# A change to a kernel

A Trainium2 kernel in Tile. Each change is traced through the code before it is run; then its result is given, and at the end why.

## The inputs

From the reference program:

~~~python
D_MODEL = 1024
BATCH = 1
SEQ = 1024
DEPTH = 1
N_ATT_HEADS = 4
ATT_DK = 64
ATT_DV = 2 * ATT_DK
ATT_QK_W = N_ATT_HEADS * 2 * ATT_DK
ATT_V_W = N_ATT_HEADS * ATT_DV
Q_BLOCK = 128
CHUNK = 128
SGU_GROUPS = 4
SGU_GROUP_DIM = 128
SGU_W = SGU_GROUPS * SGU_GROUP_DIM
IN_W = 2 * ATT_QK_W + ATT_V_W + 2 * SGU_W
BRANCH_W = ATT_V_W + SGU_W
N_EXPERTS = 16
CAP_FACTOR = 2
D_FF_EXPERT = 2048
EPS = 1e-6
kernel_name = "hybrid_diffattn_sgu_ec_moe_encoder"
_drawn_inputs = setup_inputs
def setup_inputs(seed: int = 0) -> dict:
    key = jax.random.key(seed)
    ks = jax.random.split(key, 24)
    f32 = jnp.float32
    L, D = DEPTH, D_MODEL
    nrm = lambda k, shape, scale: jax.random.normal(k, shape, f32) * scale
    return {
        "x": jax.random.normal(ks[0], (BATCH, SEQ, D), f32),
        "norm_mix_g": 1.0 + nrm(ks[1], (L, D), 0.02),
        "w_in": nrm(ks[2], (L, D, IN_W), D ** -0.5),
        "w_gate": nrm(ks[3], (L, D, 2 * D), D ** -0.5),
        "b_gate": nrm(ks[4], (L, 2 * D), 0.02),
        "lam_q1": nrm(ks[5], (L, ATT_DK), 0.1),
        "lam_k1": nrm(ks[6], (L, ATT_DK), 0.1),
        "lam_q2": nrm(ks[7], (L, ATT_DK), 0.1),
        "lam_k2": nrm(ks[8], (L, ATT_DK), 0.1),
        "subln_g": 1.0 + nrm(ks[9], (L, ATT_DV), 0.02),
        "sgu_ln_g": 1.0 + nrm(ks[10], (L, SGU_W), 0.02),
        "sgu_ln_b": nrm(ks[11], (L, SGU_W), 0.02),
        "sgu_w": nrm(ks[12], (L, SGU_GROUPS, CHUNK, CHUNK), CHUNK ** -0.5),
        "sgu_b": 1.0 + nrm(ks[13], (L, SGU_GROUPS, CHUNK), 0.02),
        "w_branch": nrm(ks[14], (L, BRANCH_W, D), (BRANCH_W // 2) ** -0.5),
        "w_out": nrm(ks[15], (L, D, D), D ** -0.5),
        "norm_ffn_g": 1.0 + nrm(ks[16], (L, D), 0.02),
        "w_router": nrm(ks[17], (L, D, N_EXPERTS), D ** -0.5),
        "w_e_gate": nrm(ks[18], (L, N_EXPERTS, D, D_FF_EXPERT), D ** -0.5),
        "w_e_up": nrm(ks[19], (L, N_EXPERTS, D, D_FF_EXPERT), D ** -0.5),
        "w_e_down": nrm(ks[20], (L, N_EXPERTS, D_FF_EXPERT, D), D_FF_EXPERT ** -0.5),
        "final_norm_g": 1.0 + nrm(ks[21], (D,), 0.02),
    }
def setup_inputs(seed=0):
    import zlib
    import numpy as np
    out = dict(_drawn_inputs(seed))
    spreads = {}
    factors = {'b_gate': 8.0,
     'lam_q1': 8.0,
     'lam_k2': 3.091,
     'subln_g': 5.011,
     'sgu_ln_g': 6.726,
     'sgu_ln_b': 7.367,
     'sgu_b': 7.644,
     'norm_ffn_g': 4.49,
     'final_norm_g': 2.749}
    for name, (base, spread) in spreads.items():
        noise = np.random.default_rng([zlib.crc32(name.encode()), seed]).standard_normal(out[name].shape)
        drawn = base * np.exp(spread * noise) if base else spread * noise
        out[name] = __import__('jax').numpy.asarray(drawn.astype(out[name].dtype))
    for name, factor in factors.items():
        out[name] = (out[name] * factor).astype(out[name].dtype)
    return out
~~~

## The kernel

This version passes the check below.

~~~python
import math
from contextlib import ExitStack
import concourse.bass as bass
import concourse.tile as tile
from concourse import mybir
from concourse._compat import with_exitstack
F32 = mybir.dt.float32
F32R = mybir.dt.float32r
BF = mybir.dt.bfloat16
I32 = mybir.dt.int32
AF = mybir.ActivationFunctionType
OP = mybir.AluOpType
AX = mybir.AxisListType
S, D = 1024, 1024
H = 4
E, CAP = 16, 128
EPS = 1e-6
LAMBDA_INIT = 0.2
NSLOT = 30
NEXTRA = 16
POOLC = 512
PU, PS_, PG, PV, PQK, PBS, PBA, PO = 0, 4, 8, 24, 28, 36, 40, 44
NPRE = 52
def slope(h):
    return 2.0 ** (-8.0 * (h + 1) / H)
def f32(ap):
    return ap.bitcast(F32)
@with_exitstack
def block_kernel(ctx, tc, x, wpre, wexp, cols, rows, sguw, out):
    nc = tc.nc
    ctx.enter_context(tc.manual_schedule())
    cst = ctx.enter_context(tc.tile_pool(name="cst", bufs=1))
    big = ctx.enter_context(tc.tile_pool(name="big", bufs=1))
    sml = ctx.enter_context(tc.tile_pool(name="sml", bufs=2))
    ext = ExitStack()
    extra = {"pool": ext.enter_context(tc.tile_pool(name="ext0", bufs=1))}
    psp = ctx.enter_context(tc.tile_pool(name="psp", bufs=1, space=bass.MemoryType.PSUM))
    drm = ctx.enter_context(tc.tile_pool(name="drm", bufs=1, space=bass.MemoryType.DRAM))
    def slot(shape, dt, name):
        return big.tile(shape, dt, name=name, tag="s", bufs=NSLOT)
    def slot2(shape, dt, name):
        return extra["pool"].tile(shape, dt, name=name, tag="s2", bufs=NEXTRA)
    def pbig(name, shape=(128, 1024)):
        return psp.tile(list(shape), F32, name=name, tag="P", bufs=3)
    def psml(name, shape=(128, 512)):
        return psp.tile(list(shape), F32, name=name, tag="t", bufs=2)
    mm = nc.tensor.matmul
    raw, hi, lo = {}, {}, {}
    state = {"load": 0, "split": 0, "live2": 0}
    where = {0: False, 1: False}
    NPIECE = NPRE + E * 48
    order, place = [], {}
    for j in range(E * 4 + 1):
        if j < E * 4:
            place["gu", j] = NPRE + len(order)
            order += [j * 12 + k for k in range(8)]
        if j > 0:
            place["down", j - 1] = NPRE + len(order)
            order += [(j - 1) * 12 + 8 + k for k in range(4)]
    def load(i):
        in2 = i >= NPRE and state["live2"] < NEXTRA
        state["live2"] += in2
        where[i] = in2
        t = (slot2 if in2 else slot)([128, 1024], F32, "raw")
        src = wpre[i] if i < NPRE else wexp[order[i - NPRE]]
        nc.sync.dma_start(t, src)
        raw[i] = t
    def split(i):
        h = slot([128, 1024], F32R, "whi")
        l = slot([128, 1024], F32R, "wlo")
        r = raw.pop(i)
        nc.scalar.activation(h, r, AF.Copy)
        nc.vector.tensor_sub(l, r, f32(h))
        hi[i], lo[i] = h, l
        state["live2"] -= where.pop(i)
    def advance(i, sa, ra, end=NPIECE):
        while state["load"] <= min(i + ra, end - 1):
            load(state["load"])
            state["load"] += 1
        while state["split"] <= min(i + sa, end - 1):
            split(state["split"])
            state["split"] += 1
    def stream(i, sa, room):
        while state["split"] <= min(i + sa, NPIECE - 1):
            if state["load"] == state["split"]:
                load(state["load"])
                state["load"] += 1
            split(state["split"])
            state["split"] += 1
        while state["load"] < NPIECE and state["load"] - state["split"] + 2 * (state["split"] - i) < room:
            load(state["load"])
            state["load"] += 1
    def take(i):
        return hi.pop(i), lo.pop(i)
    colt = cst.tile([128, 33 + 128], F32, name="colt")
    nc.gpsimd.dma_start(colt, cols)
    g_mix, b_gate, g_sub, g_ffn = colt[:, 0:8], colt[:, 8:24], colt[:, 24:25], colt[:, 25:33]
    w_r = colt[:, 33:161].rearrange("p (k e) -> p k e", k=8)
    ramp = cst.tile([128, 128], F32, name="ramp")
    nc.gpsimd.iota(ramp, pattern=[[1, 128]], base=0, channel_multiplier=-1,
                   allow_small_or_imprecise_dtypes=True)
    ident = cst.tile([128, 128], F32, name="ident")
    nc.vector.tensor_scalar(ident, ramp, 0.0, None, op0=OP.is_equal)
    tri = cst.tile([128, 128], BF, name="tri")
    nc.vector.tensor_scalar(tri, ramp, 0.0, None, op0=OP.is_ge)
    ones_b = cst.tile([128, 128], BF, name="ones_b")
    nc.vector.memset(ones_b, 1.0)
    ones_f = cst.tile([128, 128], F32, name="ones_f")
    nc.vector.memset(ones_f, 1.0)
    slots_f = cst.tile([128, 128], F32, name="slots_f")
    nc.gpsimd.iota(slots_f, pattern=[[1, 128]], base=1, channel_multiplier=0,
                   allow_small_or_imprecise_dtypes=True)
    tabs = cst.tile([128, 1920], F32, name="tabs")
    nc.gpsimd.iota(tabs, pattern=[[1, 1920]], base=-896, channel_multiplier=-1,
                   allow_small_or_imprecise_dtypes=True)
    stat = cst.tile([128, 8, 8], F32, name="stat")
    acc_d = drm.tile([S, D], F32, name="acc_d")
    h2_d = drm.tile([S, D], F32, name="h2_d")
    gate_d = drm.tile([16, 128, 1024], F32, name="gate_d")
    stk_d = drm.tile([15, 128, 1024], F32R, name="stk_d")
    def bcast_row(t, lo_, n):
        nc.gpsimd.dma_start(t, bass.AP(tensor=rows.tensor, offset=rows.offset + lo_, ap=[[0, 128], [1, n]]))
    def rstd_of(dst, ssq, n, eng=None):
        nc.vector.tensor_scalar(dst, ssq, 1.0 / n, EPS, op0=OP.mult, op1=OP.add)
        nc.vector.reciprocal(dst, dst)
        nc.scalar.activation(dst, dst, AF.Sqrt)
    xt = []
    for t in range(8):
        v = slot([128, 1024], F32, "x")
        nc.sync.dma_start(v, x[t * 128:(t + 1) * 128, :])
        xt.append(v)
        if t == 3:
            load(0)
            load(1)
            state["load"] = 2
    hT = [(slot2([128, 1024], F32R, "hTh"), slot2([128, 1024], F32R, "hTl")) for _ in range(8)]
    def norm_x(n):
        for t in range(4 * n, 4 * n + 4):
            j = slot([128, 1024], F32, "junk")
            nc.scalar.activation(j, xt[t], AF.Square, accum_out=stat[:, 0, t:t + 1])
            rstd_of(stat[:, 1, t:t + 1], stat[:, 0, t:t + 1], D)
            nc.vector.tensor_scalar(xt[t], xt[t], stat[:, 1, t:t + 1], None, op0=OP.mult)
    def turn_x(n):
        for k in range(8):
            p = psml("pT") if k % 2 else pbig("pTb", (128, 512))
            for j in range(4):
                nc.tensor.transpose(p[:, j * 128:(j + 1) * 128], xt[4 * n + j][:, k * 128:(k + 1) * 128], ident)
            h_, l_ = hT[k][0][:, n * 512:(n + 1) * 512], hT[k][1][:, n * 512:(n + 1) * 512]
            nc.scalar.activation(h_, p, AF.Copy, scale=g_mix[:, k:k + 1])
            nc.vector.scalar_tensor_tensor(l_, p, g_mix[:, k:k + 1], f32(h_), op0=OP.mult, op1=OP.subtract)
    def gemm_t(p, w, rh, halves=(0, 1), cut=lambda w, k: w[:, k * 128:(k + 1) * 128], nk=8):
        wh, wl = w
        for ns in (halves if isinstance(halves[0], tuple) else (halves,)):
            for k in range(nk):
                rhh, rhl = rh[k]
                for a, b, first, last in ((wh, rhh, k == 0, False), (wh, rhl, False, False),
                                          (wl, rhh, False, k == nk - 1)):
                    for n in ns:
                        mm(p[:, n * 512:(n + 1) * 512], cut(a, k), b[:, n * 512:(n + 1) * 512],
                           start=first, stop=last)
    def gemm_n(p, lhs, ws):
        for k in range(8):
            lh, ll = lhs(k)
            wh, wl = ws[k // 2]
            wh, wl = wh[:, (k % 2) * 512:(k % 2 + 1) * 512], wl[:, (k % 2) * 512:(k % 2 + 1) * 512]
            mm(p, lh, wh, start=(k == 0), stop=False)
            mm(p, lh, wl, start=False, stop=False)
            mm(p, ll, wh, start=False, stop=(k == 7))
    SA, RA = 2, 5
    norm_x(0)
    turn_x(0)
    advance(PU, 1, 1)
    w0, w1 = take(PU), take(PU + 1)
    pu0, pu1 = pbig("pu"), pbig("pu")
    gemm_t(pu0, w0, hT, halves=(0,))
    norm_x(1)
    gemm_t(pu1, w1, hT, halves=(0,))
    turn_x(1)
    lng = slot([128, 2, 512], F32, "lng")
    bcast_row(lng, 0, 1024)
    sgub = slot([128, 768], F32, "sgub")
    bcast_row(sgub, 1024, 768)
    swt = slot([128, 4, 128], F32, "swt")
    nc.gpsimd.dma_start(swt, sguw)
    uT = []
    for b in range(4):
        if b < 2:
            p = (pu0, pu1)[b]
            gemm_t(p, (w0, w1)[b], hT, halves=(1,))
        else:
            advance(PU + b, SA, RA)
            p = pbig("pu")
            gemm_t(p, take(PU + b), hT)
        u = slot([128, 1024], F32, "uT")
        nc.scalar.activation(u, p, AF.Gelu)
        uT.append(u)
    xt = w0 = w1 = None
    def col_tok(t):
        return lambda k: (hT[k][0][:, t * 128:(t + 1) * 128], hT[k][1][:, t * 128:(t + 1) * 128])
    advance(PS_, 3, 5)
    ws = [take(PS_ + j) for j in range(4)]
    sn = []
    for tp in range(4):
        p = pbig("psn")
        v = slot([128, 2, 512], F32, "sn")
        for j in range(2):
            t = 2 * tp + j
            gemm_n(p[:, j * 512:(j + 1) * 512], col_tok(t), ws)
            nc.scalar.activation(v[:, j], p[:, j * 512:(j + 1) * 512], AF.Gelu, accum_out=stat[:, 2, t:t + 1])
            nc.vector.tensor_scalar(stat[:, 3, t:t + 1], stat[:, 2, t:t + 1], -1.0 / 512, None, op0=OP.mult)
            nc.vector.tensor_scalar(v[:, j], v[:, j], stat[:, 3, t:t + 1], None, op0=OP.add)
            jk = slot([128, 512], F32, "junk")
            nc.scalar.activation(jk, v[:, j], AF.Square, accum_out=stat[:, 4, t:t + 1])
        sn.append(v)
    ws = None
    rstd_of(stat[:, 5, :], stat[:, 4, :], 512)
    for t in range(8):
        v = sn[t // 2][:, t % 2]
        nc.vector.scalar_tensor_tensor(v, v, stat[:, 5, t:t + 1], lng[:, 0], op0=OP.mult, op1=OP.mult)
        nc.vector.tensor_add(v, v, lng[:, 1])
    nc.scalar.activation(tabs, tabs, AF.Abs)
    nc.scalar.activation(tabs, tabs, AF.Copy, scale=-1.0)
    lam = cst.tile([128, 4], F32, name="lam")
    lj = cst.tile([128, 64], F32, name="lj")
    for j in range(2):
        o = 512 + 128 * j
        nc.vector.scalar_tensor_tensor(lj, sgub[:, o:o + 64], 1.0, sgub[:, o + 64:o + 128], op0=OP.mult,
                                       op1=OP.mult, accum_out=lam[:, j:j + 1])
    def gate_block(b):
        advance(PG + b, SA, RA)
        p = pbig("pg")
        gemm_t(p, take(PG + b), hT)
        g = slot([128, 1024], F32, "gst")
        nc.scalar.activation(g, p, AF.Sigmoid, bias=b_gate[:, b:b + 1])
        nc.gpsimd.dma_start(gate_d[b], g)
    for b in range(2):
        gate_block(b)
    bT = uT
    for g in range(4):
        p = pbig("pz")
        for c in range(8):
            mm(p[:, c * 128:(c + 1) * 128], sn[c // 2][:, c % 2, g * 128:(g + 1) * 128], swt[:, g, :],
               start=True, stop=True)
        z = slot([128, 8, 128], F32, "z")
        nc.vector.tensor_tensor(z, p.rearrange("p (c t) -> p c t", c=8),
                                sgub[:, None, g * 128:(g + 1) * 128].to_broadcast([128, 8, 128]), op=OP.add)
        nc.vector.tensor_mul(uT[g], uT[g], z.rearrange("p c t -> p (c t)"))
    for b in range(2, 16):
        gate_block(b)
    nc.scalar.activation(lam[:, 0:2], lam[:, 0:2], AF.Exp)
    nc.vector.tensor_sub(lam[:, 2:3], lam[:, 1:2], lam[:, 0:1])
    nc.vector.tensor_scalar(lam[:, 2:3], lam[:, 2:3], -LAMBDA_INIT, None, op0=OP.add)
    advance(PV, 3, 5)
    ws = [take(PV + j) for j in range(4)]
    vv = [(slot([128, 8, 128], F32R, "vh"), slot([128, 8, 128], F32R, "vl")) for _ in range(H)]
    for tp in range(4):
        p = pbig("pv")
        for j in range(2):
            gemm_n(p[:, j * 512:(j + 1) * 512], col_tok(2 * tp + j), ws)
        pr = p.rearrange("p (a h d) -> p a h d", a=2, h=H)
        for h, (vh, vl) in enumerate(vv):
            nc.scalar.activation(vh[:, 2 * tp:2 * tp + 2], pr[:, :, h], AF.Copy)
            nc.vector.tensor_sub(vl[:, 2 * tp:2 * tp + 2], pr[:, :, h], f32(vh[:, 2 * tp:2 * tp + 2]))
    ws = None
    stk = {}
    for h in range(H):
        Q = [slot([128, 1024], F32R, f"Q{c}") for c in range(2)]
        K = [slot([128, 1024], F32R, f"K{c}") for c in range(2)]
        LQ = slot([128, 1024], F32R, "LQ")
        LK = slot([128, 1024], F32R, "LK")
        for j, (dst, lw, sc) in enumerate(((Q, LQ, 0.125 / slope(h)), (K, LK, 1.0))):
            advance(PQK + 2 * h + j, 1, 3, PBS)
            p = pbig("pqk")
            gemm_t(p, take(PQK + 2 * h + j), hT)
            for c in range(2):
                r, o = slice(64 * c, 64 * c + 64), slice(64 - 64 * c, 128 - 64 * c)
                nc.scalar.activation(dst[c][r], p[r], AF.Copy, scale=sc)
                nc.vector.scalar_tensor_tensor(lw[r], p[r], sc, f32(dst[c][r]), op0=OP.mult, op1=OP.subtract)
                nc.gpsimd.dma_start(dst[c][o], dst[c][r] if j == 0 else lw[r])
        st = [Q[0], Q[1], K[0], K[1], LQ]
        if h >= 1:
            for j in range(5):
                nc.gpsimd.dma_start(stk_d[(h - 1) * 5 + j], st[j])
        else:
            stk[h] = st
    hT = None
    ext.close()
    att = ExitStack()
    attp = att.enter_context(tc.tile_pool(name="attp", bufs=1))
    oT = []
    steps = [(h, qt) for h in range(H) for qt in range(8)]
    PR, AA, AT, ZZ = {}, {}, {}, {}
    ssq = cst.tile([128, 32], F32, name="ssq")
    zall = cst.tile([128, 2, 32], F32, name="zall")
    def scores(i):
        h, qt = steps[i]
        Q0, Q1, K0, K1, LQ = stk[h]
        PR[i] = []
        for c, (Qc, Kc) in enumerate(((Q0, K0), (Q1, K1))):
            p = pbig("pS")
            r = slice(64 * c, 64 * c + 64)
            qs = slice(qt * 128, qt * 128 + 128)
            for n in range(2):
                ns = slice(n * 512, n * 512 + 512)
                mm(p[:, ns], Qc[:, qs], Kc[:, ns], start=True, stop=False)
                mm(p[:, ns], LQ[r, qs], Kc[r, ns], start=False, stop=True)
            PR[i].append(p)
        if qt == 7:
            stk.pop(h)
    def biasmax(i, c):
        h, qt = steps[i]
        if c == 0:
            ZZ[i] = sml.tile([128, 8], F32, name="zz", bufs=4)
        s = slot([128, 1024], F32, "sc")
        nc.vector.tensor_tensor_reduce(s, PR[i][c], tabs[:, 896 - qt * 128:1920 - qt * 128], -slope(h), 3.0e38,
                                       op0=OP.add, op1=OP.min, accum_out=ZZ[i][:, c:c + 1])
        PR[i][c] = s
    def expo(i, c):
        s = PR[i][c]
        nc.scalar.activation(s, s, AF.Exp, bias=ZZ[i][:, c:c + 1], scale=-1.0, accum_out=zall[:, c, i:i + 1])
    def weight(i):
        zz = ZZ.pop(i)
        p0, p1 = PR.pop(i)
        nc.vector.reciprocal(zz[:, 2:3], zall[:, 1, i:i + 1])
        nc.vector.scalar_tensor_tensor(zz[:, 3:4], zz[:, 2:3], zall[:, 0, i:i + 1], lam[:, 2:3], op0=OP.mult,
                                       op1=OP.mult)
        a, b = slice(0, POOLC), slice(POOLC, 1024)
        nc.gpsimd.tensor_tensor(p1[:, a], p1[:, a], zz[:, 3:4].to_broadcast([128, POOLC]), op=OP.mult)
        nc.gpsimd.tensor_tensor(p0[:, a], p0[:, a], p1[:, a], op=OP.add)
        nc.vector.scalar_tensor_tensor(p0[:, b], p1[:, b], zz[:, 3:4], p0[:, b], op0=OP.mult, op1=OP.add)
        AA[i] = p0
    def turn(i):
        a = AA[i]
        p = pbig("pA", (128, 8, 128))
        for k in range(8):
            nc.tensor.transpose(p[:, k, :], a[:, k * 128:(k + 1) * 128], ident)
        AA[i] = p
    def a_hi(i):
        qt = steps[i][1]
        if qt % 4 == 0:
            AT[0] = attp.tile([128, 8, 512], F32R, name="aTh", bufs=2)
            AT[1] = attp.tile([128, 8, 512], F32R, name="aTl", bufs=2)
        q4 = (qt % 4) * 128
        nc.scalar.activation(AT[0][:, :, q4:q4 + 128], AA[i], AF.Copy)
    def a_lo(i):
        h, qt = steps[i]
        q4 = (qt % 4) * 128
        nc.vector.tensor_sub(AT[1][:, :, q4:q4 + 128], AA.pop(i), f32(AT[0][:, :, q4:q4 + 128]))
        if qt % 4 == 3:
            for part in range(4):
                todo.append((h, qt // 4, AT[0], AT[1], part))
    todo = []
    OA = {}
    def av():
        if not todo:
            return
        h, g, th, tl, part = todo.pop(0)
        if part == 0:
            if g == 0:
                oT.append(slot([128, 1024], F32, "oT"))
            OA[0] = psml("pO")
        p = OA[0]
        vh, vl = vv[h]
        for k in range(2 * part, 2 * part + 2):
            mm(p, vh[:, k, :], th[:, k, :], start=(k == 0), stop=False)
            mm(p, vl[:, k, :], th[:, k, :], start=False, stop=False)
            mm(p, vh[:, k, :], tl[:, k, :], start=False, stop=(k == 7))
        if part == 3:
            nc.scalar.activation(oT[h][:, g * 512:g * 512 + 512], p, AF.Copy)
    n = len(steps)
    for i in range(-1, n + 6):
        if i + 1 < n:
            h, qt = steps[i + 1]
            if h < 3 and qt < 5:
                stk.setdefault(h + 1, []).append(slot([128, 1024], F32R, f"ST{qt}"))
                nc.gpsimd.dma_start(stk[h + 1][qt], stk_d[h * 5 + qt])
            if (h, qt) == (3, 4):
                advance(PBS - 1, 0, 3)
            scores(i + 1)
        if 0 < i <= n:
            turn(i - 1)
            a_hi(i - 1)
        av()
        if i + 1 < n:
            biasmax(i + 1, 0)
            expo(i + 1, 0)
        if 0 <= i < n:
            weight(i)
        if i + 1 < n:
            biasmax(i + 1, 1)
            expo(i + 1, 1)
        if 0 < i <= n:
            a_lo(i - 1)
    vv = None
    att.close()
    moe = ExitStack()
    extra["pool"] = moe.enter_context(tc.tile_pool(name="ext1", bufs=1))
    bhl = []
    for g in range(4):
        bh, bl = slot([128, 1024], F32R, "bh"), slot([128, 1024], F32R, "bl")
        nc.scalar.activation(bh, bT[g], AF.Copy)
        nc.vector.tensor_sub(bl, bT[g], f32(bh))
        bhl.append((bh, bl))
    bT = uT = None
    g_sub8 = cst.tile([128, 1], F32, name="g_sub8")
    nc.vector.tensor_scalar(g_sub8, g_sub, 1.0 - LAMBDA_INIT, None, op0=OP.mult)
    ahl = []
    def sumsq():
        p2 = psml("pq", (128, 32))
        for h in range(H):
            sq = slot([128, 1024], F32, "sq")
            nc.scalar.activation(sq, oT[h], AF.Square)
            for j in range(8):
                mm(p2[:, h * 8 + j:h * 8 + j + 1], sq[:, j * 128:(j + 1) * 128], ones_f[:, 0:1], start=True,
                   stop=True)
        zinv = cst.tile([128, 32], F32, name="zinv")
        nc.vector.reciprocal(zinv, zall[:, 0])
        nc.vector.tensor_tensor(ssq, p2, zinv, op=OP.mult)
        nc.vector.tensor_mul(ssq, ssq, zinv)
        rstd_of(ssq, ssq, 128)
        nc.vector.tensor_mul(ssq, ssq, zinv)
    def subln(h):
        ah, al = slot([128, 1024], F32R, "ah"), slot([128, 1024], F32R, "al")
        sq = slot([128, 1024], F32, "sq")
        p = pbig("pss")
        for j in range(8):
            nc.tensor.transpose(p[:, j * 128:(j + 1) * 128], ssq[:, h * 8 + j:h * 8 + j + 1].to_broadcast([128, 128]),
                                ident)
        nc.vector.scalar_tensor_tensor(sq, oT[h], g_sub8, p, op0=OP.mult, op1=OP.mult)
        nc.scalar.activation(ah, sq, AF.Copy)
        nc.vector.tensor_sub(al, sq, f32(ah))
        ahl.append((ah, al))
    def gate_in(b):
        g = slot([128, 1024], F32, "gin")
        nc.sync.dma_start(g, gate_d[b])
        return g
    mx = []
    for dt in range(8):
        if dt % 2 == 0:
            advance(PBS + dt // 2, SA, RA)
            w = take(PBS + dt // 2)
        m = gate_in(8 + dt)
        p = pbig("pys")
        gemm_t(p, w, bhl, nk=4, cut=lambda w, k, o=(dt % 2) * 512: w[:, o + k * 128:o + (k + 1) * 128])
        nc.vector.tensor_mul(m, m, p)
        mx.append(m)
        if dt == 1:
            sumsq()
        if 3 <= dt < 7:
            subln(dt - 3)
    oT = bhl = None
    mT = [(slot2([128, 8, 128], F32R, "mh"), slot2([128, 8, 128], F32R, "ml")) for _ in range(8)]
    state["live2"] = 16
    for dt in range(8):
        if dt % 2 == 0:
            advance(PBA + dt // 2, SA, RA)
            w = take(PBA + dt // 2)
        ga = gate_in(dt)
        p = pbig("pya")
        gemm_t(p, w, ahl, nk=4, cut=lambda w, k, o=(dt % 2) * 512: w[:, o + k * 128:o + (k + 1) * 128])
        nc.vector.tensor_mul(ga, ga, p)
        nc.vector.tensor_add(ga, ga, mx[dt])
        mx[dt] = None
        for t, (mh, ml) in enumerate(mT):
            nc.scalar.activation(mh[:, dt, :], ga[:, t * 128:(t + 1) * 128], AF.Copy)
            nc.vector.tensor_sub(ml[:, dt, :], ga[:, t * 128:(t + 1) * 128], f32(mh[:, dt, :]))
    ahl = None
    gfb = slot([128, 1024], F32, "gfb")
    bcast_row(gfb, 1792, 1024)
    wr = cst.tile([128, 8, 16], F32, name="wr")
    nc.vector.tensor_tensor(wr, w_r, g_ffn[:, :, None].to_broadcast([128, 8, 16]), op=OP.mult)
    advance(PO, 7, 7)
    wo = [take(PO + k) for k in range(8)]
    def prefetch(n):
        for _ in range(n):
            load(state["load"])
            state["load"] += 1
    aff = cst.tile([128, 8, 16], F32, name="aff")
    theta = cst.tile([16, 1], F32, name="theta")
    def sort_steps(t):
        pt = psml("paT", (16, 128))
        nc.tensor.transpose(pt, aff[:, t, :], ident)
        cur = sml.tile([16, 128], F32, name="row", bufs=2)
        nc.vector.tensor_scalar(cur, pt, 1.0 if t == 0 else -1.0, None, op0=OP.mult)
        dst = sml.tile([16, 128], F32, name="srt", bufs=4)
        for r in range(16):
            yield
            nc.vector.max(dst[:, 8 * r:8 * r + 8], cur)
            if r < 15:
                yield
                nx = sml.tile([16, 128], F32, name="srw", bufs=4)
                nc.vector.match_replace(nx, dst[:, 8 * r:8 * r + 8], cur, -3.0e38)
                cur = nx
        SRT[t] = dst
    def merge_steps(t):
        m = sml.tile([16, 128], F32, name="bit", bufs=4)
        yield
        nc.vector.scalar_tensor_tensor(m, SRT.pop(t), -1.0, SRT.pop("top"), op0=OP.mult, op1=OP.max)
        d = 64 if t < 7 else 0
        while d:
            nx = sml.tile([16, 128], F32, name="bit", bufs=4)
            a = m.rearrange("p (b two d) -> p b two d", two=2, d=d)
            b = nx.rearrange("p (b two d) -> p b two d", two=2, d=d)
            yield
            nc.vector.tensor_tensor(b[:, :, 0], a[:, :, 0], a[:, :, 1], op=OP.max)
            yield
            nc.vector.tensor_tensor(b[:, :, 1], a[:, :, 0], a[:, :, 1], op=OP.min)
            m = nx
            d //= 2
        SRT["top"] = m
    SRT = {}
    def weave(*gens):
        gens = list(gens)
        while gens:
            for g in list(gens):
                if next(g, gens) is gens:
                    gens.remove(g)
    def some(g, n):
        for _ in range(n):
            next(g, None)
    X2, RS = {}, {}
    def out_mm(t, hooks):
        xr = slot([128, 1024], F32, "xr")
        nc.sync.dma_start(xr, x[t * 128:(t + 1) * 128, :])
        p = pbig("po")
        mh, ml = mT[t]
        for k in range(8):
            if k in hooks:
                hooks[k]()
            wh, wl = wo[k]
            for a, b, f, l in ((mh, wh, k == 0, False), (mh, wl, False, False), (ml, wh, False, k == 7)):
                for n in range(2):
                    mm(p[:, n * 512:(n + 1) * 512], a[:, k, :], b[:, n * 512:(n + 1) * 512], start=f, stop=l)
        state["live2"] -= 2
        prefetch(2)
        X2[t] = xr, p
    def add_x(t):
        xr, p = X2[t]
        nc.vector.tensor_add(xr, xr, p)
        nc.gpsimd.dma_start(acc_d[t * 128:t * 128 + 128, :], xr)
        X2[t] = xr
    RT = {}
    def route_a(t):
        xr = X2[t]
        xT = slot([128, 8, 128], F32, "xT")
        pt = pbig("pxT", (128, 8, 128))
        for k in range(8):
            nc.tensor.transpose(pt[:, k, :], xr[:, k * 128:(k + 1) * 128], ident)
        h2 = slot([128, 1024], F32, "h2")
        rs = sml.tile([128, 8], F32, name="rs", bufs=3)
        nc.scalar.activation(h2, xr, AF.Square, accum_out=rs[:, 0:1])
        nc.scalar.activation(xT, pt, AF.Copy)
        rstd_of(rs[:, 1:2], rs[:, 0:1], D)
        nc.gpsimd.tensor_tensor(h2, xr, rs[:, 1:2].to_broadcast([128, 1024]), op=OP.mult)
        nc.gpsimd.tensor_tensor(h2, h2, gfb, op=OP.mult)
        nc.gpsimd.dma_start(h2_d[t * 128:t * 128 + 128, :], h2)
        RT[t] = xT, rs
    def route_b(t):
        xT, rs = RT.pop(t)
        pl = psml("pl", (128, 16))
        for k in range(8):
            mm(pl, xT[:, k, :], wr[:, k, :], start=(k == 0), stop=(k == 7))
        nc.vector.tensor_reduce(rs[:, 2:3], pl, axis=AX.X, op=OP.max)
        nc.vector.scalar_tensor_tensor(rs[:, 3:4], rs[:, 2:3], -1.0, rs[:, 1:2], op0=OP.mult, op1=OP.mult)
        nc.scalar.activation(aff[:, t, :], pl, AF.Exp, bias=rs[:, 3:4], scale=rs[:, 1:2], accum_out=rs[:, 4:5])
        nc.vector.reciprocal(rs[:, 5:6], rs[:, 4:5])
        nc.vector.tensor_scalar(aff[:, t, :], aff[:, t, :], rs[:, 5:6], None, op0=OP.mult)
    sorts = {}
    def start_sort(t):
        sorts[t] = sort_steps(t)
        some(sorts[t], 1)
        if t == 1:
            SRT["top"] = SRT.pop(0)
    for t in range(8):
        hooks = {}
        if t >= 2:
            hooks[1] = lambda: start_sort(t - 2)
        if t >= 1:
            hooks[4] = lambda: route_a(t - 1)
        out_mm(t, hooks)
        if t >= 2:
            weave(*([sorts.pop(t - 2)] + ([merge_steps(t - 3)] if t >= 4 else [])))
        if t >= 1:
            route_b(t - 1)
        add_x(t)
    start_sort(6)
    route_a(7)
    s6, m5 = sorts.pop(6), merge_steps(5)
    for _ in range(8):
        some(s6, 1)
        some(m5, 1)
    route_b(7)
    some(s6, 2)
    some(m5, 2)
    start_sort(7)
    weave(s6, m5, sorts.pop(7))
    weave(merge_steps(6))
    weave(merge_steps(7))
    nc.vector.tensor_reduce(theta, SRT["top"], axis=AX.X, op=OP.min)
    mT = wo = None
    prefetch(18)
    pth = psml("pth", (128, 16))
    nc.tensor.transpose(pth, theta.to_broadcast([16, 128]), ident[:16, :16])
    thb = cst.tile([128, 16], F32, name="thb")
    nc.vector.tensor_copy(thb, pth)
    thbb = thb[:, None, :].to_broadcast([128, 8, 16])
    gt = cst.tile([128, 8, 16], BF, name="gt")
    eq = cst.tile([128, 8, 16], BF, name="eq")
    nc.vector.tensor_tensor(eq, aff, thbb, op=OP.is_equal)
    nc.vector.tensor_tensor(gt, aff, thbb, op=OP.is_gt)
    def prefix(p, m, last):
        mm(p, tri, m, start=True, stop=False)
        for t in range(1, 8):
            mm(p[:, t:, :], ones_b, m[:, t - 1:t, :].to_broadcast([128, 8 - t, 16]), start=False,
               stop=last and t == 7)
    pc = psml("pc", (128, 8, 16))
    prefix(pc, eq, False)
    for t in range(8):
        mm(pc, ones_b, gt[:, t:t + 1, :].to_broadcast([128, 8, 16]), start=False, stop=(t == 7))
    sel = cst.tile([128, 8, 16], BF, name="sel")
    nc.vector.scalar_tensor_tensor(sel, pc, float(CAP), eq, op0=OP.is_le, op1=OP.mult)
    nc.vector.tensor_add(sel, sel, gt)
    pc2 = psml("pc2", (128, 8, 16))
    prefix(pc2, sel, True)
    slotm = cst.tile([128, 8, 16], F32, name="slotm")
    nc.vector.tensor_tensor(slotm, pc2, sel, op=OP.mult)
    aux = cst.tile([128, 8, 16, 5], BF, name="aux")
    tmp = cst.tile([128, 8, 16], F32, name="auxt")
    nc.gpsimd.iota(aux[:, :, :, 0], pattern=[[1, 8], [0, 16]], base=0, channel_multiplier=0,
                   allow_small_or_imprecise_dtypes=True)
    nc.gpsimd.iota(aux[:, :, :, 1], pattern=[[0, 8], [0, 16]], base=0, channel_multiplier=1,
                   allow_small_or_imprecise_dtypes=True)
    nc.vector.tensor_copy(aux[:, :, :, 2], aff)
    nc.vector.tensor_tensor(tmp, aff, aux[:, :, :, 2], op=OP.subtract)
    nc.vector.tensor_copy(aux[:, :, :, 3], tmp)
    nc.vector.tensor_tensor(aux[:, :, :, 4], tmp, aux[:, :, :, 3], op=OP.subtract)
    IDX, GV, XS, XT, HT, GU = {}, {}, {}, {}, {}, {}
    def prep(e):
        oh = slot([128, 8, 128], BF, "oh")
        nc.vector.tensor_tensor(oh, slots_f[:, None, :].to_broadcast([128, 8, 128]),
                                slotm[:, :, e:e + 1].to_broadcast([128, 8, 128]), op=OP.is_equal)
        pa = psml("pa", (128, 8))
        for t in range(8):
            mm(pa[:, 0:5], oh[:, t, :], aux[:, t, e, :], start=(t == 0), stop=(t == 7))
        ax = sml.tile([128, 8], F32, name="ax", bufs=3)
        nc.vector.tensor_copy(ax[:, 0:5], pa[:, 0:5])
        idx = sml.tile([128, 1], I32, name="idx", bufs=3)
        nc.vector.scalar_tensor_tensor(idx, ax[:, 0:1], 128.0, ax[:, 1:2], op0=OP.mult, op1=OP.add)
        nc.vector.tensor_add(ax[:, 5:6], ax[:, 2:3], ax[:, 3:4])
        nc.vector.tensor_add(ax[:, 6:7], ax[:, 5:6], ax[:, 4:5])
        xs = slot([128, 1024], F32, "xs")
        nc.gpsimd.indirect_dma_start(out=xs, out_offset=None, in_=h2_d[:, :],
                                     in_offset=bass.IndirectOffsetOnAxis(ap=idx[:, :1], axis=0))
        IDX[e], GV[e], XS[e] = idx, ax[:, 6:7], xs
    def xst(e):
        xh, xl = slot([128, 8, 128], F32R, "xh"), slot([128, 8, 128], F32R, "xl")
        for j in range(2):
            pt = psml("pxs", (128, 4, 128))
            for k in range(4):
                nc.tensor.transpose(pt[:, k, :], XS[e][:, (4 * j + k) * 128:(4 * j + k + 1) * 128], ident)
            js = slice(4 * j, 4 * j + 4)
            nc.scalar.activation(xh[:, js], pt, AF.Copy)
            nc.vector.tensor_sub(xl[:, js], pt, f32(xh[:, js]))
        XS.pop(e)
        XT[e] = (xh, xl)
    MSA, ROOM = 4, 33
    def gu(e, q, mid):
        xh, xl = XT[e]
        p = pbig("pgu")
        base = place["gu", e * 4 + q]
        for k in range(8):
            if k == 4:
                mid()
            stream(base + k, MSA, ROOM)
            wh, wl = take(base + k)
            for a, b, f, l in ((xh, wh, k == 0, False), (xh, wl, False, False), (xl, wh, False, k == 7)):
                for n in range(2):
                    mm(p[:, n * 512:(n + 1) * 512], a[:, k, :], b[:, n * 512:(n + 1) * 512], start=f, stop=l)
        hh = slot([128, 2, 512], F32, "hh")
        nc.scalar.activation(hh[:, 0], p[:, 0:512], AF.Silu)
        nc.vector.tensor_mul(hh[:, 1], hh[:, 0], p[:, 512:1024])
        HT[e, q] = hh
    Y = {}
    def turn_h(e, q):
        hh = HT[e, q]
        pt = psml("pht", (128, 4, 128))
        for f in range(4):
            nc.tensor.transpose(pt[:, f, :], hh[:, 1, f * 128:(f + 1) * 128], ident)
        ht = slot([128, 2, 4, 128], F32R, "ht")
        nc.scalar.activation(ht[:, 0], pt, AF.Copy)
        nc.vector.tensor_sub(ht[:, 1], pt, f32(ht[:, 0]))
        HT[e, q] = ht
    def down(e, q):
        ht = HT.pop((e, q))
        if q == 0:
            Y[e] = pbig("py")
        p = Y[e]
        base = place["down", e * 4 + q]
        for f in range(4):
            stream(base + f, MSA, ROOM)
            wh, wl = take(base + f)
            st, en = q == 0 and f == 0, q == 3 and f == 3
            for a, b, s_, l in ((0, wh, st, False), (0, wl, False, False), (1, wh, False, en)):
                for n in range(2):
                    mm(p[:, n * 512:(n + 1) * 512], ht[:, a, f, :], b[:, n * 512:(n + 1) * 512],
                       start=s_, stop=l)
        if q == 3 and e == E - 1:
            y = slot([128, 1024], F32, "y")
            j = slot([128, 1024], F32, "fj")
            nc.vector.scalar_tensor_tensor(y, p, GV[e], LAST[0], op0=OP.mult, op1=OP.add)
            rs = sml.tile([128, 8], F32, name="rs", bufs=3)
            nc.scalar.activation(j, y, AF.Square, accum_out=rs[:, 0:1])
            rstd_of(rs[:, 1:2], rs[:, 0:1], D)
            nc.vector.scalar_tensor_tensor(j, y, rs[:, 1:2], LAST[1], op0=OP.mult, op1=OP.mult)
            nc.gpsimd.indirect_dma_start(out=out[:, :], out_offset=bass.IndirectOffsetOnAxis(
                ap=IDX[e][:, :1], axis=0), in_=j, in_offset=None)
        elif q == 3:
            y = slot([128, 1024], F32, "y")
            nc.scalar.activation(y, p, AF.Copy, scale=GV[e])
            nc.gpsimd.indirect_dma_start(out=acc_d[:, :], out_offset=bass.IndirectOffsetOnAxis(
                ap=IDX[e][:, :1], axis=0), in_=y, in_offset=None, compute_op=OP.add)
            Y.pop(e)
    LAST = []
    def finals_in():
        gn = slot([128, 1024], F32, "gn")
        bcast_row(gn, 2816, 1024)
        own = slot([128, 1024], F32, "own")
        nc.gpsimd.indirect_dma_start(out=own, out_offset=None, in_=acc_d[:, :],
                                     in_offset=bass.IndirectOffsetOnAxis(ap=IDX[E - 1][:, :1], axis=0))
        LAST.extend((own, gn))
        for t in range(8):
            v = slot([128, 1024], F32, "fx")
            nc.sync.dma_start(v, acc_d[t * 128:(t + 1) * 128, :])
            LAST.append(v)
    def finals_out():
        rs = cst.tile([128, 2, 8], F32, name="rsf")
        fx, gn = LAST[2:], LAST[1]
        for t in range(8):
            j = slot([128, 1024], F32, "fj")
            nc.scalar.activation(j, fx[t], AF.Square, accum_out=rs[:, 0, t:t + 1])
        rstd_of(rs[:, 1], rs[:, 0], D)
        for t in range(8):
            nc.vector.scalar_tensor_tensor(fx[t], fx[t], rs[:, 1, t:t + 1], gn, op0=OP.mult, op1=OP.mult)
            nc.sync.dma_start(out[t * 128:(t + 1) * 128, :], fx[t])
    prep(0)
    stream(NPRE, 3, 37)
    xst(0)
    prev = None
    for e in range(E):
        for q in range(4):
            def mid():
                if prev:
                    turn_h(*prev)
                if q == 2 and e + 1 < E:
                    xst(e + 1)
                if q == 0 and e + 1 < E:
                    prep(e + 1)
            gu(e, q, mid)
            if (e, q) == (E - 1, 3):
                finals_in()
            if prev:
                down(*prev)
            prev = (e, q)
    turn_h(*prev)
    stream(NPIECE - 4, 4, ROOM)
    finals_out()
    down(*prev)
    moe.close()
def _pack(inputs):
    import numpy as np
    a = {k: np.asarray(v) for k, v in inputs.items()}
    w_in, w_gate, w_br, w_out = a["w_in"][0], a["w_gate"][0], a["w_branch"][0], a["w_out"][0]
    def cols(w):
        return [b.reshape(8, 128, 128).transpose(1, 0, 2).reshape(128, 1024)
                for b in np.split(w, w.shape[1] // 128, axis=1)]
    def wide(w):
        return [w[256 * j:256 * j + 256].reshape(2, 128, 512).transpose(1, 0, 2).reshape(128, 1024)
                for j in range(4)]
    def branch(w):
        v = w.reshape(4, 128, 4, 2, 128).transpose(2, 1, 3, 0, 4)
        return [v[j].reshape(128, 1024) for j in range(4)]
    q, k, v, u, s = (w_in[:, 512 * j:512 * j + 512] for j in range(5))
    qk = [m for pair in zip(cols(q), cols(k)) for m in pair]
    pre = cols(u) + wide(s) + cols(w_gate) + wide(v) + qk + branch(w_br[512:]) + branch(w_br[:512]) \
        + [w_out[128 * j:128 * j + 128] for j in range(8)]
    wpre = np.stack(pre)
    ex = np.empty((E, 4, 12, 128, 1024), w_out.dtype)
    gate, up, down = a["w_e_gate"][0], a["w_e_up"][0], a["w_e_down"][0]
    ex[:, :, :8, :, :512] = gate.reshape(E, 8, 128, 4, 512).transpose(0, 3, 1, 2, 4)
    ex[:, :, :8, :, 512:] = up.reshape(E, 8, 128, 4, 512).transpose(0, 3, 1, 2, 4)
    ex[:, :, 8:] = down.reshape(E, 4, 4, 128, 1024)
    colv = np.concatenate([a["norm_mix_g"][0].reshape(8, 128).T, a["b_gate"][0].reshape(16, 128).T,
                           a["subln_g"][0].reshape(1, 128).T, a["norm_ffn_g"][0].reshape(8, 128).T,
                           a["w_router"][0].reshape(8, 128, 16).transpose(1, 0, 2).reshape(128, 128)], axis=1)
    rowv = np.concatenate([a["sgu_ln_g"][0], a["sgu_ln_b"][0], a["sgu_b"][0].reshape(-1),
                           a["lam_q1"][0], a["lam_k1"][0], a["lam_q2"][0], a["lam_k2"][0],
                           a["norm_ffn_g"][0], a["final_norm_g"]])
    sguw = a["sgu_w"][0].transpose(2, 0, 1)
    return [("x", a["x"][0]), ("wpre", wpre), ("wexp", ex.reshape(E * 48, 128, 1024)), ("cols", colv),
            ("rows", rowv), ("sguw", sguw)]
def kernel(**inputs):
    import numpy as _np
    import concourse.bacc as _bacc
    from concourse.bass_utils import run_bass_kernel_spmd as _run
    nc = _bacc.Bacc("TRN2", target_bir_lowering=False, num_devices=1)
    arrays, args = {}, []
    for name, a in _pack(inputs):
        a = _np.ascontiguousarray(a)
        arrays[name] = a
        args.append(nc.dram_tensor(name, a.shape, mybir.dt.from_np(a.dtype), kind="ExternalInput").ap())
    args.append(nc.dram_tensor("out_0", (S, D), F32, kind="ExternalOutput").ap())
    with tile.TileContext(nc) as tc:
        block_kernel(tc, *args)
    r = _run(nc, [arrays], core_ids=[0])
    return r.results[0]["out_0"].reshape(1, S, D)
~~~

## The check

Each version is built for the chip and then run in the instruction-level simulator with its race detector on. The run must end, and the outputs must be finite and agree with the reference within bounds. A version can fail by a data race, a semaphore race, a deadlock, NaN or inf, wrong values, a read of memory that it has not written, or a refusal by the build. The simulator fills memory that was never written with NaN and refuses most reads of bytes that still belong to an earlier tile. Tile gives a tile its slot at its first write; tiles of one tag take their slots in the order in which the code first writes them, while other ready work may be reordered; a deadlock over slots is found when the kernel is built.

## Change 1, to the kernel above

~~~diff
--- before.py
+++ after.py
@@ -19,6 +19,7 @@
 NSLOT = 30
 NEXTRA = 16
 POOLC = 512
+FILL = (0, 2, 2, 1)
 PU, PS_, PG, PV, PQK, PBS, PBA, PO = 0, 4, 8, 24, 28, 36, 40, 44
 NPRE = 52
 def slope(h):
@@ -337,134 +338,199 @@
         AA[i] = p
     def a_hi(i):
         qt = steps[i][1]
-        if qt % 4 == 0:
-            AT[0] = attp.tile([128, 8, 512], F32R, name="aTh", bufs=2)
-            AT[1] = attp.tile([128, 8, 512], F32R, name="aTl", bufs=2)
-        q4 = (qt % 4) * 128
-        nc.scalar.activation(AT[0][:, :, q4:q4 + 128], AA[i], AF.Copy)
+        if qt % 2 == 0:
+            AT[0] = attp.tile([128, 8, 256], F32R, name="aTh", bufs=2)
+            AT[1] = attp.tile([128, 8, 256], F32R, name="aTl", bufs=2)
+        q2 = (qt % 2) * 128
+        nc.scalar.activation(AT[0][:, :, q2:q2 + 128], AA[i], AF.Copy)
     def a_lo(i):
         h, qt = steps[i]
-        q4 = (qt % 4) * 128
-        nc.vector.tensor_sub(AT[1][:, :, q4:q4 + 128], AA.pop(i), f32(AT[0][:, :, q4:q4 + 128]))
-        if qt % 4 == 3:
-            for part in range(4):
-                todo.append((h, qt // 4, AT[0], AT[1], part))
+        q2 = (qt % 2) * 128
+        nc.vector.tensor_sub(AT[1][:, :, q2:q2 + 128], AA.pop(i), f32(AT[0][:, :, q2:q2 + 128]))
+        if qt % 2 == 1:
+            for part in range(2):
+                todo.append((h, qt // 2, AT[0], AT[1], part))
     todo = []
     OA = {}
     def av():
         if not todo:
             return
         h, g, th, tl, part = todo.pop(0)
-        if part == 0:
+        if part == 0 and g % 2 == 0:
             if g == 0:
                 oT.append(slot([128, 1024], F32, "oT"))
             OA[0] = psml("pO")
-        p = OA[0]
+        p = OA[0][:, (g % 2) * 256:(g % 2 + 1) * 256]
         vh, vl = vv[h]
-        for k in range(2 * part, 2 * part + 2):
+        for k in range(4 * part, 4 * part + 4):
             mm(p, vh[:, k, :], th[:, k, :], start=(k == 0), stop=False)
             mm(p, vl[:, k, :], th[:, k, :], start=False, stop=False)
             mm(p, vh[:, k, :], tl[:, k, :], start=False, stop=(k == 7))
-        if part == 3:
-            nc.scalar.activation(oT[h][:, g * 512:g * 512 + 512], p, AF.Copy)
+        if part == 1:
+            nc.scalar.activation(oT[h][:, g * 256:g * 256 + 256], p, AF.Copy)
+            if g == 3:
+                vv[h] = None
+    bhl = []
+    def split_b(g):
+        bh = attp.tile([128, 1024], F32R, name="bh", bufs=4)
+        bl = attp.tile([128, 1024], F32R, name="bl", bufs=4)
+        nc.scalar.activation(bh, bT[g], AF.Copy)
+        nc.vector.tensor_sub(bl, bT[g], f32(bh))
+        bT[g] = None
+        bhl.append((bh, bl))
+    def gate_in(b):
+        g = slot([128, 1024], F32, "gin")
+        nc.sync.dma_start(g, gate_d[b])
+        return g
+    late = []
+    def finish(m, ns, p, dt):
+        nc.vector.tensor_mul(m[:, ns], m[:, ns], p)
+        if ns.stop == 1024:
+            nc.sync.dma_start(gate_d[8 + dt], m)
+    def branch_b():
+        for dt in range(8):
+            if dt % 2 == 0:
+                w = take(PBS + dt // 2)
+            m = gate_in(8 + dt)
+            for n in range(2):
+                if dt % 2 and n == 0:
+                    advance(PBS + dt // 2 + 1, 0, 1)
+                ns = slice(n * 512, n * 512 + 512)
+                p = psml("pys")
+                for k in range(4):
+                    o = (dt % 2) * 512 + k * 128
+                    for c, (x_, y_) in enumerate(((0, 0), (0, 1), (1, 0))):
+                        mm(p, w[x_][:, o:o + 128], bhl[k][y_][:, ns], start=(k == 0 and c == 0),
+                           stop=(k == 3 and c == 2))
+                    if k == 1:
+                        yield
+                late.append((finish, m, ns, p, dt))
+                yield
+    g_sub8 = cst.tile([128, 1], F32, name="g_sub8")
+    nc.vector.tensor_scalar(g_sub8, g_sub, 1.0 - LAMBDA_INIT, None, op0=OP.mult)
+    zinv = cst.tile([128, 32], F32, name="zinv")
+    p2 = []
+    ahl = []
+    def squares(h):
+        sq = slot([128, 1024], F32, "sq")
+        nc.scalar.activation(sq, oT[h], AF.Square)
+        return sq
+    def sumsq(h, sq):
+        p = psml("pq", (128, 8))
+        for j in range(8):
+            mm(p[:, j:j + 1], sq[:, j * 128:(j + 1) * 128], ones_f[:, 0:1], start=True, stop=True)
+        c = slice(8 * h, 8 * h + 8)
+        nc.vector.reciprocal(zinv[:, c], zall[:, 0, c])
+        nc.vector.tensor_tensor(ssq[:, c], p, zinv[:, c], op=OP.mult)
+        nc.vector.tensor_mul(ssq[:, c], ssq[:, c], zinv[:, c])
+    def fac(c):
+        rstd_of(ssq[:, c], ssq[:, c], 128)
+        nc.vector.tensor_mul(ssq[:, c], ssq[:, c], zinv[:, c])
+    def subln(h):
+        ah, al = slot([128, 1024], F32R, "ah"), slot([128, 1024], F32R, "al")
+        sq = slot([128, 1024], F32, "sq")
+        for n in range(2):
+            p = psml("pss")
+            for j in range(4):
+                c = h * 8 + n * 4 + j
+                nc.tensor.transpose(p[:, j * 128:(j + 1) * 128], ssq[:, c:c + 1].to_broadcast([128, 128]), ident)
+            ns = slice(n * 512, n * 512 + 512)
+            nc.vector.scalar_tensor_tensor(sq[:, ns], oT[h][:, ns], g_sub8, p, op0=OP.mult, op1=OP.mult)
+        nc.scalar.activation(ah, sq, AF.Copy)
+        nc.vector.tensor_sub(al, sq, f32(ah))
+        oT[h] = None
+        ahl.append((ah, al))
     n = len(steps)
-    for i in range(-1, n + 6):
+    fill = branch_b()
+    SQ = {}
+    for i in range(-1, n + 3):
         if i + 1 < n:
             h, qt = steps[i + 1]
             if h < 3 and qt < 5:
                 stk.setdefault(h + 1, []).append(slot([128, 1024], F32R, f"ST{qt}"))
                 nc.gpsimd.dma_start(stk[h + 1][qt], stk_d[h * 5 + qt])
-            if (h, qt) == (3, 4):
-                advance(PBS - 1, 0, 3)
             scores(i + 1)
         if 0 < i <= n:
             turn(i - 1)
             a_hi(i - 1)
         av()
+        if i == -1:
+            advance(PBS, 0, 1)
+        if i >= 1:
+            for _ in range(FILL[i] if i < len(FILL) else 1):
+                next(fill, None)
         if i + 1 < n:
             biasmax(i + 1, 0)
             expo(i + 1, 0)
         if 0 <= i < n:
             weight(i)
+        if -1 <= i < 1:
+            split_b(2 * i + 2)
         if i + 1 < n:
             biasmax(i + 1, 1)
             expo(i + 1, 1)
+        if -1 <= i < 1:
+            split_b(2 * i + 3)
         if 0 < i <= n:
             a_lo(i - 1)
+        while late:
+            f, *args = late.pop(0)
+            f(*args)
+        if 28 <= i < 31:
+            SQ[i - 28] = squares(i - 28)
+        if 29 <= i < 32:
+            sumsq(i - 29, SQ.pop(i - 29))
+        if i == 31:
+            fac(slice(0, 24))
+        if 32 <= i < 35:
+            subln(i - 32)
     vv = None
+    sq = squares(3)
+    for _ in range(4):
+        next(fill, None)
+    sumsq(3, sq)
+    fac(slice(24, 32))
+    for _ in fill:
+        pass
+    while late:
+        f, *args = late.pop(0)
+        f(*args)
+    bT = uT = bhl = None
     att.close()
     moe = ExitStack()
     extra["pool"] = moe.enter_context(tc.tile_pool(name="ext1", bufs=1))
-    bhl = []
-    for g in range(4):
-        bh, bl = slot([128, 1024], F32R, "bh"), slot([128, 1024], F32R, "bl")
-        nc.scalar.activation(bh, bT[g], AF.Copy)
-        nc.vector.tensor_sub(bl, bT[g], f32(bh))
-        bhl.append((bh, bl))
-    bT = uT = None
-    g_sub8 = cst.tile([128, 1], F32, name="g_sub8")
-    nc.vector.tensor_scalar(g_sub8, g_sub, 1.0 - LAMBDA_INIT, None, op0=OP.mult)
-    ahl = []
-    def sumsq():
-        p2 = psml("pq", (128, 32))
-        for h in range(H):
-            sq = slot([128, 1024], F32, "sq")
-            nc.scalar.activation(sq, oT[h], AF.Square)
-            for j in range(8):
-                mm(p2[:, h * 8 + j:h * 8 + j + 1], sq[:, j * 128:(j + 1) * 128], ones_f[:, 0:1], start=True,
-                   stop=True)
-        zinv = cst.tile([128, 32], F32, name="zinv")
-        nc.vector.reciprocal(zinv, zall[:, 0])
-        nc.vector.tensor_tensor(ssq, p2, zinv, op=OP.mult)
-        nc.vector.tensor_mul(ssq, ssq, zinv)
-        rstd_of(ssq, ssq, 128)
-        nc.vector.tensor_mul(ssq, ssq, zinv)
-    def subln(h):
-        ah, al = slot([128, 1024], F32R, "ah"), slot([128, 1024], F32R, "al")
-        sq = slot([128, 1024], F32, "sq")
-        p = pbig("pss")
-        for j in range(8):
-            nc.tensor.transpose(p[:, j * 128:(j + 1) * 128], ssq[:, h * 8 + j:h * 8 + j + 1].to_broadcast([128, 128]),
-                                ident)
-        nc.vector.scalar_tensor_tensor(sq, oT[h], g_sub8, p, op0=OP.mult, op1=OP.mult)
-        nc.scalar.activation(ah, sq, AF.Copy)
-        nc.vector.tensor_sub(al, sq, f32(ah))
-        ahl.append((ah, al))
-    def gate_in(b):
-        g = slot([128, 1024], F32, "gin")
-        nc.sync.dma_start(g, gate_d[b])
-        return g
-    mx = []
+    mT = [(slot2([128, 8, 128], F32R, "mh"), slot2([128, 8, 128], F32R, "ml")) for _ in range(8)]
+    state["live2"] = 16
+    def branch_a(p, w, dt, ks):
+        for k in ks:
+            o = (dt % 2) * 512 + k * 128
+            for c, (x_, y_) in enumerate(((0, 0), (0, 1), (1, 0))):
+                for n in range(2):
+                    ns = slice(n * 512, n * 512 + 512)
+                    mm(p[:, ns], w[x_][:, o:o + 128], ahl[k][y_][:, ns], start=(k == 0 and c == 0),
+                       stop=(k == 3 and c == 2))
+    P = {}
     for dt in range(8):
         if dt % 2 == 0:
-            advance(PBS + dt // 2, SA, RA)
-            w = take(PBS + dt // 2)
-        m = gate_in(8 + dt)
-        p = pbig("pys")
-        gemm_t(p, w, bhl, nk=4, cut=lambda w, k, o=(dt % 2) * 512: w[:, o + k * 128:o + (k + 1) * 128])
-        nc.vector.tensor_mul(m, m, p)
-        mx.append(m)
-        if dt == 1:
-            sumsq()
-        if 3 <= dt < 7:
-            subln(dt - 3)
-    oT = bhl = None
-    mT = [(slot2([128, 8, 128], F32R, "mh"), slot2([128, 8, 128], F32R, "ml")) for _ in range(8)]
-    state["live2"] = 16
-    for dt in range(8):
-        if dt % 2 == 0:
-            advance(PBA + dt // 2, SA, RA)
+            advance(PBA + dt // 2, 1, 3)
             w = take(PBA + dt // 2)
-        ga = gate_in(dt)
-        p = pbig("pya")
-        gemm_t(p, w, ahl, nk=4, cut=lambda w, k, o=(dt % 2) * 512: w[:, o + k * 128:o + (k + 1) * 128])
-        nc.vector.tensor_mul(ga, ga, p)
-        nc.vector.tensor_add(ga, ga, mx[dt])
-        mx[dt] = None
+        ga, gb = gate_in(dt), gate_in(8 + dt)
+        if dt == 0:
+            P[0], P[1] = pbig("pya"), pbig("pya")
+            branch_a(P[0], w, 0, range(3))
+            branch_a(P[1], w, 1, range(3))
+            subln(3)
+        if dt > 1:
+            P[dt] = pbig("pya")
+            branch_a(P[dt], w, dt, range(4))
+        else:
+            branch_a(P[dt], w, dt, (3,))
+        nc.vector.tensor_mul(ga, ga, P.pop(dt))
+        nc.vector.tensor_add(ga, ga, gb)
         for t, (mh, ml) in enumerate(mT):
             nc.scalar.activation(mh[:, dt, :], ga[:, t * 128:(t + 1) * 128], AF.Copy)
             nc.vector.tensor_sub(ml[:, dt, :], ga[:, t * 128:(t + 1) * 128], f32(mh[:, dt, :]))
-    ahl = None
+    ahl = oT = None
     gfb = slot([128, 1024], F32, "gfb")
     bcast_row(gfb, 1792, 1024)
     wr = cst.tile([128, 8, 16], F32, name="wr")
~~~

### Trace

1. The diff, in order:
   - `FILL` is added.
   - `a_hi`/`a_lo` use `[128, 8, 256]` tiles, a new pair every two steps.
   - `av` runs two parts per 256-column group, two groups per `pO` bank, and sets `vv[h] = None`.
   - `split_b` moves the `bh`/`bl` split into `attp`.
   - `branch_b` is a generator using tag `t` (`pys`), slots `gin` and weights PBS. `finish` stores the product back into `gate_d[8 + dt]`.
   - `squares`, `sumsq` and `subln` work per head and `fac` on a slice of columns, with `pq` and `pss` in tag `t`.
   - The loop now runs to `n + 3`, with drains after it.
   - The PBA part keeps P[0] and P[1] open around `subln(3)` and rereads `gate_d[8 + dt]`.

2. Group timing. Iteration i runs `a_lo(i-1)`, so odd qt means i is even. At i=2, group 0 of head 0 is queued; `av` takes its parts at i=3 and i=4. Group 1 is queued at i=4 and taken at 5 and 6. The last group (head 3, g=3) is queued at i=32 and taken at 33 and 34. `range(-1, n + 3)` ends at 34, so `oT[3]` is complete before `squares(3)`. Columns g*256 for g=0..3 cover 1024, and keys 4*part to 4*part+3 cover eight.

3. Are the two `aTh` buffers enough? They are first written at i=1, 3, 5. The third reuses the first, whose reads are at i=3 and 4, ahead of i=5. This closes.

4. Can the second group in a `pO` bank spoil the first? Group g odd opens with `start=(k == 0)` in the same 2 KiB bank. The Trainium skill's PSUM page states that such a first matmul clears the bits over the bank, not the data. The even group has already issued its k=7 matmul, so nothing still accumulates there. The copy of the even half meets the next matmul in one bank, and Tile orders two engines on a bank of one tensor. No fault follows.

5. `split_b`: i=-1 gives g=0 and 1; i=0 gives 2 and 3. The first `next(fill)` is at i=1, so `bhl` has all four entries. `bT[g]` was written before attention and is read before being set to None. Space: `bh`/`bl` take 8 × 4 KiB = 32 KiB; the four `aT` buffers take 4 × 8 KiB = 32 KiB. The sum, 64 KiB, equals the earlier 4 × 16 KiB.

6. Weights. The earlier calls end at `PBS`, so load and split both stand there. `advance(PBS, 0, 1)` at i=-1 loads PBS and PBS+1 and splits PBS. At dt=1, `advance(PBS + 1, 0, 1)` splits PBS+1 before dt=2 takes it. At dt=7 it splits PBA, which `take(PBA)` later finds. Every `take` has its split.

7. Tag `s`, 30 slots, around i=3, where dt=1 begins: `vv` 8, two heads of `stk` 10, `sc` 2, `oT` 1, `gin` 1 plus one storing, old weights 2, raws 2 and new halves 2, in all 29. Then one raw is released, giving 28. `biasmax(4, 0)` makes 29, `weight(3)` releases `p1`, and `biasmax(4, 1)` restores 29. At i=11 head 0's `vv` is gone (last use i=10), which covers the extra `oT`. At the tail `stk` holds one head. The tag fits.

8. Tag `t`, two banks. `pO` is open from i≡3 to i≡2 (mod 4). Nexts done after iteration i≥2 number i+2: i=1 gives 2, i=2 gives 4, i=3 gives 5. There are 8 × 2 × 2 = 32 yields, so at odd i a `pys` is half done and at even i it finishes. A new `pO` at i=7, 11, ... finds the previous one copied out at i=6, 10, ... and precedes that iteration's new `pys`.

9. Does `sumsq(0)` at i=29 find a bank? After i=29, 31 nexts are done: the last `pys` is half filled. `pO` (head 3, groups 0 and 1) was opened at i=27 and ends at i=30. Both banks are held when `pq` is reached in code order. The holders need, at i=30, `mm(p, vh[:, k, :], ...)` with its copy, and the last `pys` matmuls with `finish`. None of these reads `pq`, `ssq` or `zinv`, and none is a first write of tag `t`. By the stated slot rule only first writes of a tag keep code order, and other ready work may go ahead; so `pys` or `pO` can complete and free a bank. The next first write in the tag after `pq` is `sumsq(1)`'s, after those completions. If the engine streams kept strict code order under `manual_schedule()`, PE would stand at `pq` for ever. The printed lines do not define that call, so this is the main risk.

10. Other tag `t` users: at i=30 both holders finish before `sumsq(1)`. `subln(0..2)` at i=32..34 uses the bank beside `pO`, one `pss` at a time, each read by DVE before the next is needed. The 32 yields end at i=30; the call at i=31 ends the generator, so the drains after the loop are empty.

11. Statistics. `oT[2]` ends at i=26 and is squared at i=30. `sumsq(2)` at i=31 precedes `fac(slice(0, 24))`, and `subln(0)` follows at i=32. `sumsq(3)` and `fac(slice(24, 32))` precede `subln(3)`. `zinv` columns are written by the reciprocal before each read. The factor matches the former one: sum × zinv², rstd, × zinv.

12. `gate_d[8 + dt]` is read, multiplied by halves, and stored once `ns.stop == 1024`. The later `gate_in(8 + dt)` rereads a Tile DRAM tile, so the store is tracked. The DMA page warns that queue order alone does not order DMAs; Tile's completion wait does. The sum `ga + gb` is the old `ga + mx[dt]`.

13. PBA: P[0] and P[1] are separate `P` tiles, each half one bank, k=0..2 then k=3 after `ahl[3]` is appended. Start and stop occur once per half. `mT` reuses the closed `attp` space, with releases after the last `bh` read. No conflict appears.

14. The forecast is a pass. The riskiest new access is the first write of `pq` at i=29, with both tag `t` banks held. It is closed by the independence of the i=30 `av` and `fill` work, provided that work may overtake the waiting `pq`. Should it not, the first failure would be a deadlock at build.

Verdict before the run: it passes the check (chance of passing: 57 in 100).

### Result

The version deadlocked.

~~~text
DeadlockException: Deadlock detected!
Tile pq_4281 (needed by I-4282, InstMatmult from kernel.py::421) is waiting for a slot of tag 't' of pool 'psp' (bufs=2); all of that tag's slots are held by pO_4129, pys_4259.
If the tiles on a line above must be live at the same time, raise bufs= for their tag or give some of them another tag.
  line 878, in kernel: with tile.TileContext(nc) as tc:
~~~

## Trying a fix

Step 9 names this risk, and the message confirms it: `pq_4281`, from `sumsq(0)` at i=29, waits with `pO_4129` and `pys_4259` holding both tag `t` banks until i=30. The repair starts `sumsq` at i=30 and moves `fac` along with it.

~~~diff
--- before.py
+++ after.py
@@ -479,7 +479,7 @@
         if 28 <= i < 31:
             SQ[i - 28] = squares(i - 28)
-        if 29 <= i < 32:
-            sumsq(i - 29, SQ.pop(i - 29))
-        if i == 31:
+        if 30 <= i < 33:
+            sumsq(i - 30, SQ.pop(i - 30))
+        if i == 32:
             fac(slice(0, 24))
         if 32 <= i < 35:
~~~

At i=30 `av` copies out `pO` and `finish` reads the last `pys`, both ahead of `sumsq(0)`, so two banks are free. At i=31 and 32 only one `pO` stands beside `pq`. `fac` at i=32 still follows `sumsq(2)` and precedes `subln(0)`. Three `sq` tiles now live together at i=30, about 25 of 30 slots. The main risk is a fault in the branch or memory reuse code that the deadlock hid. Chance of passing: 85 in 100.

The patched version passed the check.

The run confirms that with `sumsq` from i=30 the build orders every instruction and the outputs agree; the patched version was not run on a chip. The patch cures the fault. It gives up one iteration: `sumsq(0)` to `sumsq(2)` and the first `fac` each come one later, so `fac` now shares i=32 with `sumsq(2)` and `subln(0)`. The count of about 25 slots was not printed by the run. The code shows no other place to mend.

## Why change 1 failed

The rule is about the order of work: a tile's first write can go ahead only once at least one slot of its tag is free. If every slot is held by a tile with an access still ordered behind that write, no slot ever becomes free.

Here those accesses are the last matmuls into `pO` and `pys`, with the copy and the multiply that read their results. In code order the matmuls stand behind those of `sumsq(0)`, and all of them are tensor engine work. The build did not move them ahead, likely because `tc.manual_schedule()` keeps the code's order; the message does not say so.

The original kernel called `sumsq()` after the attention loop, with every `pO` copied out and `pys` in tag `P`.

On a chip. The build stops while the instructions are being ordered, so no program exists and nothing reaches a chip.

The trace in hindsight. Step 9 found the exact place and counts, then answered with "other ready work may go ahead; so `pys` or `pO` can complete and free a bank". That took permission to reorder as ground enough to expect that the build would reorder these matmuls. The printed line `ctx.enter_context(tc.manual_schedule())`, and the kernel's hand-interleaved order, pointed the other way. The step named that call as the main risk, but gave it less weight than the general slot rule.

Step 14 rested the pass on the same assumption.

Step 10 already held the repair: it finds that both tiles finish at i=30, before `sumsq(1)`. The patched version starts `sumsq` there. Step 8's alternation and steps 2, 5, 6 and 11 also hold on a recount. The runs showed no second fault.

To carry over. When a change adds or moves a tile's first write, count the tiles of its tag that are still in use at that point. If every slot is held by a tile with an access that comes later in code order, do not rely on the build to move that work ahead.
